# A change to a kernel

A Trainium2 kernel in raw Bass. Each change is traced through the code before it is run; then its result is given, and at the end why.

## The inputs

From the reference program:

~~~python
D_MODEL = 1024
BATCH = 1
SEQ = 256
DEPTH = 2
D_FF = 2816
EPS = 1e-6
NSA_HEADS = 8
NSA_KV_GROUPS = 2
HEAD_DIM = 64
NSA_WIDTH = NSA_HEADS * HEAD_DIM
KV_WIDTH = NSA_KV_GROUPS * HEAD_DIM
CMP_BLOCK = 32
CMP_STRIDE = 16
CMP_HIDDEN = 128
SLC_BLOCK = 64
RATIO = SLC_BLOCK // CMP_STRIDE
SLC_TOP_N = 16
WINDOW = 512
Q_BLOCK = 128
FORCE_BONUS = 1e4
CONV_WIDTH = 512
CONV_K = 3
IN_SIZES = (NSA_WIDTH, 3 * NSA_HEADS, KV_WIDTH, KV_WIDTH, KV_WIDTH, KV_WIDTH,
            KV_WIDTH, KV_WIDTH, CONV_WIDTH, CONV_WIDTH, CONV_WIDTH)
IN_COLS = sum(IN_SIZES)
IN_SPLITS = tuple(int(s) for s in np.cumsum(IN_SIZES)[:-1])
MIX_OUT = NSA_WIDTH + CONV_WIDTH
RWKV_HEAD = 64
RWKV_HEADS = D_MODEL // RWKV_HEAD
DECAY_LORA = 64
AAA_LORA = 64
GATE_LORA = 128
LNX_EPS = 64e-5
DEPTH_2 = 1
MEM_LEN = 256
SSD_HEADS = 16
SSD_HEAD_DIM = 64
SSD_INNER = SSD_HEADS * SSD_HEAD_DIM
SSD_GROUPS = 4
SSD_STATE = 128
SSD_CONV = 4
SSD_CHUNK = 128
ATT_HEADS = 16
ATT_HEAD_DIM = 64
KV_RANK = 256
def setup_inputs(seed=0):
    out = dict(first_inputs(seed))
    for name, value in second_inputs(seed + 1).items():
        if name != "x":
            out[name + "_2"] = value
    for name, value in third_inputs(seed + 2).items():
        if name != "x":
            out[name + "_3"] = value
    return out
def setup_inputs(seed=0):
    import zlib
    import numpy as np
    out = dict(_drawn_inputs(seed))
    spreads = {}
    factors = {'gla_b_gate_3': 3.42, 'gla_norm_3': 35.028, 'kv_norm_3': 23.006, 'swa_sinks_3': 64.0}
    for name, (base, spread) in spreads.items():
        noise = np.random.default_rng([zlib.crc32(name.encode()), seed]).standard_normal(out[name].shape)
        drawn = base * np.exp(spread * noise) if base else spread * noise
        out[name] = __import__('jax').numpy.asarray(drawn.astype(out[name].dtype))
    for name, factor in factors.items():
        out[name] = (out[name] * factor).astype(out[name].dtype)
    return out
~~~

## The kernel

This version passes the check below. Parts that the changes do not touch are left out, as marked.

~~~python
import itertools
from contextlib import ExitStack
import numpy as np
import concourse.bass as bass
from concourse import mybir
P = 128
D = 1024
FF = 2816
NF = FF // P
T1 = 256
T3 = 272
W3 = 320
# ... lines 13 to 84 left out
    cos, sin, turn = np.ones((P, T3), np.float32), np.zeros((P, T3), np.float32), np.zeros((P, P), np.float32)
# ... lines 86 to 110 left out
class Line:
    def __init__(self, e, own):
        self.e, self.own, self.n, self.top = e, own, 0, {}
    def wait_ge(self, h, v):
        if self.top.get(id(h), 0) < v:
            self.top[id(h)] = v
            self.e.wait_ge(h, v)
    def mark(self, inst):
        inst.then_inc(self.own, 1)
        self.n += 1
    def turn(self):
        self.wait_ge(self.own, self.n)
    def tt(self, o, a, b, op):
        return self.e.tensor_tensor(o, a, b, op)
# ... lines 125 to 130 left out
    def cp(self, o, a):
        return self.e.tensor_copy(o, a)
# ... lines 133 to 136 left out
    def act(self, o, a, f, **kw):
        return self.e.activation(o, a, f, **kw)
# ... lines 139 to 148 left out
class Weights:
    def __init__(self, K):
        self.K, self.units = K, []
# ... lines 152 to 158 left out
        self.his, self.before, self.last = [], [], {}
# ... lines 160 to 202 left out
    def lo_pool(self, pool, upto):
        for w in range(self.at_pool, min(upto, len(self.units))):
            if w % 3 == 2:
                self.low(pool, w).then_inc(self.cvp, 1)
            self.at_pool = w + 1
# ... lines 208 to 214 left out
class K:
# ... lines 216 to 220 left out
        self.W = Weights(self)
# ... lines 222 to 231 left out
        self.yT = p3(self.place("yT", 8 * T3)[0][:, :], 8)
        self.sq_, at = self.place("sq", 8 * T3)
        self.sq, self.sqR = p3(self.sq_[:, :], 8), {
            T1: self.even("sqr", at, 8, T1), T3: p3(self.alias("sqr3", at, 8 * T3)[:, :], 8)}
# ... lines 236 to 240 left out
        self.banks = ctx.enter_context(nc.psum_tensor("ps", [P, 8, 512], F32))
        self.ps = [self.banks[:, i, :] for i in range(8)]
        self.ident, self.ones = self.c("ident"), self.c("ones")
    def hold(self, pe, bank, n):
        for _ in range(n):
            pe.mm(self.ps[bank][:, 0:P], self.ident, self.ident)
# ... lines 247 to 274 left out
    def sig(self, name, n):
        b = self.count.get(name, 0)
        self.count[name] = b + n
        return Sig(self.sem(name), b, n)
# ... lines 279 to 300 left out
        self.K = K
# ... lines 302 to 305 left out
        K, W = self.K, self.K.W
# ... lines 307 to 323 left out
        K, late = self.K, self.asked
# ... lines 325 to 341 left out
        self.K, self.prev, self.ol = K, prev, K.sem("out")
    def pe(self, pe):
        pass
    def act(self, act):
        for k in range(8):
            self.prev.upd_act(act, k)
# ... lines 348 to 357 left out
class Norm:
    def __init__(self, K, T, mult, add, bank, sq=None):
        self.K, self.T, self.mult, self.add, self.bank = K, T, mult, add, bank
        self.sq = K.sq if sq is None else sq
        self.sum, self.var, self.rs, self.spr = [K.sig(n, 1) for n in ("nsum", "nvar", "nrs", "nspr")]
# ... lines 363 to 365 left out
    def sums(self, pe, parts, first=True, final=True):
        K, ps = self.K, self.K.ps[self.bank]
        last = len(parts) - 1
        for i, (k, ready) in enumerate(parts):
            pe.wait_ge(*ready)
            for m, c, n in tiles(self.T):
                t = pe.mm(ps[0:n, m:m + 1], self.sq[:, k, c:c + n], K.ones[:, 0:1], first and i == 0 and m == 0,
                          final and i == last, True)
        if final:
            t.then_inc(self.sum.h, 1)
    def variance(self, dve, over=None, then=None):
        ps = self.K.ps[self.bank]
# ... lines 378 to 395 left out
    def spread(self, pe):
        K = self.K
        pe.wait_ge(*self.rs(0))
        for m, c, n in tiles(self.T):
            t = pe.mm(self.out[:, c:c + n], self.r[0:n, m:m + 1].broadcast_to([n, P]), K.ident[0:n, 0:n])
# ... lines 401 to 425 stand in the diff
    def act(self, act):
        K, T = self.K, self.T
# ... lines 428 to 447 stand in the diff
    def x(self, k):
        return self.xu(k)
    def upd_act(self, act, k):
        pass
# ... lines 452 to 457 stand in the diff
        dve.tt(x, x, y, ALU.add).then_inc(self.xu.h, 1)
    def upd_pool(self, pool):
        pass
class LayerExit:
    def __init__(self, K, T, down, n, half):
        self.K, self.T, self.down, self.n = K, T, down, n
        self.f = 2.0 if half else 1.0
        self.norm = Norm(K, T, 1.0 / D, self.f * self.f * 1e-5, 6)
        self.y, self.mn, self.yc, self.ysq, self.pr = [
            K.sig(*a) for a in (("y", 8), ("mean", 1), ("yc", 8), ("ysq", 8), ("pair", 3))]
        self.yn, self.xa = K.sig("yn", 8), K.sig("xa", 8)
        self.mean = down.ps(2)
    def means(self, pe):
        K, T = self.K, self.T
        pe.wait_ge(*self.y(2))
        for k in range(8):
            pe.wait_ge(*self.y(k))
            t = pe.mm(self.mean[:, 0:T], K.ones, K.yT[:, k, 0:T], k == 0, k == 7)
        t.then_inc(self.mn.h, 1)
    def squares(self):
        return [(2 * i, self.pr(i)) for i in range(3)] + [(k, self.ysq(k)) for k in (6, 7)]
    def pe(self, pe):
        K = self.K
        self.means(pe)
        K.hold(pe, 3, 7)
        for part, first, final, n in ((0, True, False, 2), (1, False, False, 2), (2, False, False, 1), (3, False, False, 0),
                                      (4, False, True, 4)):
            self.norm.sums(pe, self.squares()[part:part + 1], first, final)
            K.hold(pe, 3, n)
        self.norm.spread(pe)
        K.hold(pe, 3, 6)
    def act(self, act):
        K, T = self.K, self.T
        K.W.hi(act, self.down.upto(5))
        for k in range(8):
            act.wait_ge(*self.yc(k))
            act.act(K.sq[:, k, 0:T], K.yT[:, k, 0:T], ACT.Square).then_inc(self.ysq.h, 1)
    def dve(self, dve):
        K, T = self.K, self.T
        for n in range(8):
            dve.wait_ge(*self.down.bank(n))
            dve.stt(K.yT[:, n, 0:T], K.xT[:, n, 0:T], ALPHA * self.f, self.down.ps(n)[:, 0:T],
# ... lines 500 to 504 left out
        for k in range(8):
            y = K.yT[:, k, 0:T]
            dve.stt(y, self.mean[:, 0:T], -1.0 / D, y, ALU.mult, ALU.add).then_inc(self.yc.h, 1)
            if k in (3, 5, 7):
                i = k - 3
                dve.wait_ge(*self.ysq(i + 1))
                dve.tt(K.sq[:, i, 0:T], K.sq[:, i, 0:T], K.sq[:, i + 1, 0:T], ALU.add).then_inc(self.pr.h, 1)
        self.norm.variance(dve)
    def pool(self, pool):
        self.K.W.lo_pool(pool, self.down.upto(5))
# ... lines 515 to 517 left out
    def upd_act(self, act, k):
        K, T = self.K, self.T
        act.wait_ge(*self.yn(k))
        act.act(K.xT[:, k, 0:T], K.yT[:, k, 0:T], ACT.Identity,
                bias=K.col(f"ln{self.n}_b_2", k)).then_inc(self.xa.h, 1)
    def upd_dve(self, dve, k):
        K, T = self.K, self.T
        dve.wait_ge(*self.norm.spr(0))
        y = K.yT[:, k, 0:T]
        dve.stt(y, y, K.col(f"ln{self.n}_g_2", k), self.norm.out, ALU.mult, ALU.mult).then_inc(self.yn.h, 1)
    def upd_pool(self, pool):
        pass
class Lazy:
    def __init__(self, K, T, prev, gain, j, kept=True, led=False, bank=4):
        self.K, self.T, self.prev, self.led = K, T, prev, led
# ... lines 533 to 539 stand in the diff
        self.start = isinstance(prev, Enter)
        self.var, self.after = K.small[:, 0:3], 4e-6
    def act(self, act):
        K, T = self.K, self.T
        if self.start:
            act.wait_ge(*K.enter.gains())
            for k in range(8):
                self.high(act, k)
            K.W.hi(act, 4)
            K.enter.all(act)
            for k in range(8):
                self.square(act, k)
            return
        self.prev.upd_act(act, 0)
        for k in range(8):
            if k < 7:
                self.prev.upd_act(act, k + 1)
            self.high(act, k)
            self.square(act, k)
    def high(self, act, k):
        act.wait_ge(*self.prev.x(k))
        act.act(self.X[0][:, k, 0:self.T], self.K.xT[:, k, 0:self.T], ACT.Copy, scale=self.gain(k)).then_inc(self.hh.h, 1)
    def square(self, act, k):
        act.act(self.K.sq[:, k, 0:self.T], self.K.xT[:, k, 0:self.T], ACT.Square).then_inc(self.sq.h, 1)
    def dve(self, dve):
        K, T = self.K, self.T
# ... lines 566 to 568 left out
        for k in range(8):
# ... lines 570 to 572 left out
            dve.wait_ge(*self.hh(k))
# ... lines 574 to 579 left out
    def low(self, dve, k):
        K, T = self.K, self.T
        dve.stt(self.X[1][:, k, 0:T], K.xT[:, k, 0:T], self.gain(k), self.X[0][:, k, 0:T].bitcast(F32),
# ... lines 583 to 591 stand in the diff
    def scale(self, act):
        act.wait_ge(*self.norm.spr(0))
        act.act(self.K.rstd[:, 2, 0:self.norm.T], self.norm.out, ACT.Copy).then_inc(self.rs.h, 1)
    def root(self, pool):
        self.norm.power(pool)
class Again(Lazy):
    def __init__(self, K, T, lead, gain, j):
        self.K, self.T, self.prev, self.lead = K, T, lead, lead
        self.X = K.X[T]
        self.gain = lambda k: K.col(gain, j * 8 + k)
        self.hh, self.hl, self.rs = [K.sig(*a) for a in (("hh", 8), ("hl", 8), ("rstd", 1))]
        self.norm, self.start = lead.entry.norm, False
    def act(self, act):
        for k in range(8):
            act.wait_ge(*self.lead.done(max(k, 1)))
            self.high(act, k)
        self.lead.empty(act)
    def dve(self, dve):
        for k in range(8):
            dve.wait_ge(*self.hh(k))
            self.low(dve, k)
        self.lead.entry.variance(dve)
    def pool(self, pool):
        pass
    def root(self, pool):
        self.lead.turned(pool, self.rs)
class Split:
    AHEAD = 3
    def __init__(self, K, T, prev):
        self.K, self.T, self.prev = K, T, prev
        self.hh, self.hl = K.sig("hh", 8), K.sig("hl", 8)
    def act(self, act):
        K, T = self.K, self.T
        self.prev.upd_act(act, 0)
        for k in range(8):
            if k < 7:
                self.prev.upd_act(act, k + 1)
            act.wait_ge(*self.prev.x(k))
            act.act(K.X[T][0][:, k, 0:T], K.xT[:, k, 0:T], ACT.Copy).then_inc(self.hh.h, 1)
    def dve(self, dve):
        K, T = self.K, self.T
        for k in range(self.AHEAD):
            self.prev.upd_dve(dve, k)
        for k in range(8):
# ... lines 636 to 638 left out
            dve.wait_ge(*self.hh(k))
            dve.tt(K.X[T][1][:, k, 0:T], K.xT[:, k, 0:T], K.X[T][0][:, k, 0:T].bitcast(F32),
                   ALU.subtract).then_inc(self.hl.h, 1)
    def pool(self, pool):
        self.prev.upd_pool(pool)
class Full:
    def __init__(self, K, T, prev, gain, j=0, parts=True):
        self.K, self.T, self.prev, self.parts = K, T, prev, parts
        self.gain = lambda k: K.col(gain, j * 8 + k)
        self.sq, self.wh = K.sig("sq", 8), K.sig("whole", 8)
        if parts:
            self.hh, self.hl = K.sig("hh", 8), K.sig("hl", 8)
        self.norm = Norm(K, T, 1.0 / D, 1e-6, 4)
    def pe(self, pe):
        for k in range(8):
            self.norm.sums(pe, [(k, self.sq(k))], k == 0, k == 7)
            self.K.hold(pe, 3, 4 if k == 7 else 2 if self.T == T1 else 1)
        self.norm.spread(pe)
        self.K.hold(pe, 3, 4)
    def act(self, act):
        K, T = self.K, self.T
        for k in range(8):
            self.prev.upd_act(act, k)
            act.wait_ge(*self.prev.x(k))
            act.act(K.sq[:, k, 0:T], K.xT[:, k, 0:T], ACT.Square).then_inc(self.sq.h, 1)
        for k in range(8 * self.parts):
            act.wait_ge(*self.wh(k))
            act.act(K.X[T][0][:, k, 0:T], K.sq[:, k, 0:T], ACT.Copy).then_inc(self.hh.h, 1)
    def dve(self, dve):
        K, T = self.K, self.T
# ... lines 669 to 672 left out
        for k in range(9):
            if k < 8:
                dve.wait_ge(*self.prev.x(k))
                dve.stt(K.sq[:, k, 0:T], K.xT[:, k, 0:T], self.gain(k), self.norm.out,
                        ALU.mult, ALU.mult).then_inc(self.wh.h, 1)
            if k and self.parts:
                dve.wait_ge(*self.hh(k - 1))
                dve.tt(K.X[T][1][:, k - 1, 0:T], K.sq[:, k - 1, 0:T], K.X[T][0][:, k - 1, 0:T].bitcast(F32),
                       ALU.subtract).then_inc(self.hl.h, 1)
# ... lines 682 to 684 left out
class Down:
    BANKS = (6, 7, 0, 1, 2, 3, 4, 5)
    def __init__(self, K, T, name, src, nk, ready, free=None, spare=()):
        self.K, self.T, self.src, self.nk, self.ready, self.free = K, T, src, nk, ready, free
        self.u = K.W.add(*[K.d[name][j] for j in range(nk)], spare=spare, at=range(nk - len(spare), nk))
        self.after = self.u + nk
# ... lines 691 to 697 stand in the diff
        return self.K.ps[self.BANKS[n]]
    def bank(self, n):
        return self.fin(n) if n < 7 else self.K.W.used(self.u + self.nk - 1)
    def pe(self, pe):
        K, T, nk = self.K, self.T, self.nk
        ends = nk > 8
        groups = [range(3)] * ends + [(k,) for k in range(3 * ends, nk - 3)] + [range(nk - 3, nk)]
        for ks in groups:
# ... lines 706 to 713 stand in the diff
                    w = [x[:, n * P:(n + 1) * P] for x in K.W.views(self.u + k)]
                    t = pe.mm3(self.ps(n)[:, 0:T], w, [x[:, k, 0:T] for x in self.src], k == 0, k == nk - 1)
                    if n == 7:
                        t.then_inc(K.W.done, 1)
                    elif k == nk - 1:
                        t.then_inc(self.fin.h, 1)
    def act(self, act):
        for k in range(self.nk - 3):
            self.K.W.hi(act, min(self.u + k + self.ahead, self.upto(3)))
    def dve(self, dve):
        for k in range(self.nk - 3):
            self.K.W.lo(dve, min(self.u + k + self.ahead, self.upto(3)))
    def pool(self, pool):
        for k in range(self.nk - 3):
            self.K.W.lo_pool(pool, min(self.u + k + self.ahead, self.upto(3)))
class Ffn:
    def __init__(self, K, T, wg, wu, wd, entry, exit_):
        self.K, self.T, self.entry = K, T, entry
        self.lazy = isinstance(entry, Lazy)
        self.lead = entry.lead if self.lazy else None
        self.u = K.W.add(*[K.d[n][j] for j in range(NF) for n in (wg, wu)], spare=K.spare[T], at=(5, 6, 7))
        self.sl, self.mul, self.hfh, self.hfl = [K.sig(n, NF) for n in ("silu", "hmul", "hfh", "hfl")]
        if self.lazy:
            self.gsc = K.sig("gsc", NF)
        self.down = Down(K, T, wd, K.hf[T], NF, self.hfl, lambda n: self.mul(NF - 4 + n // 2), K.spare[T])
        self.exit = exit_(self.down)
        self.next = len(K.W.units)
    def pair(self, j):
        i = j if j < 2 else (j + 1) % 4
        return self.K.ps[2 * i], self.K.ps[2 * i + 1]
    def firsts(self, pe, u, banks):
        K, T = self.K, self.T
        for k in range(8):
            pe.wait_ge(*self.entry.hh(k))
# ... lines 748 to 752 left out
            pe.wait_ge(*self.entry.hl(k))
# ... lines 754 to 758 left out
        K, T = self.K, self.T
# ... lines 760 to 763 left out
    def pe(self, pe):
        K, T = self.K, self.T
        lead = self.lead
        start = lead or self.lazy and self.entry.start
        if not start:
            self.firsts(pe, self.u, K.ps[0:4])
        for i, k in itertools.product(range(4 * bool(start)), range(8)):
            pe.wait_ge(*self.entry.hl(k))
            K.W.need(pe, self.u + i)
            t = pe.mm3(K.ps[i][:, 0:T], K.W.col(self.u + i, k), [x[:, k, 0:T] for x in K.X[T]], k == 0, k == 7)
            if k == 7:
                t.then_inc(K.W.done, 1)
                if lead:
                    lead.between(pe, i)
# ... lines 778 to 784 stand in the diff
            g, u = self.pair(j)
            self.unit(pe, self.u + 2 * j, g)
            if j == 2 and self.lazy:
                if lead:
# ... lines 789 to 792 left out
            if lead and j == 3:
                lead.values(pe)
            if lead and j == 4:
                lead.cleared(pe)
        self.down.pe(pe)
        self.exit.pe(pe)
    def act(self, act):
        K, T, W, u = self.K, self.T, self.K.W, self.u
        self.entry.act(act)
        W.hi(act, u + 8)
        if self.lazy:
            self.entry.scale(act)
        for j in range(NF):
            tmp = K.tmp[:, j % 4, 0:T]
            if j == 4 and self.lead:
                self.lead.kept(act)
            if self.lazy:
                act.wait_ge(*self.gsc(j))
                act.act(tmp, tmp, ACT.Silu).then_inc(self.sl.h, 1)
            else:
                act.wait_ge(*W.used(u + 2 * j))
                if j > 3:
                    act.wait_ge(*self.hfl(j - 4))
                act.act(tmp, self.pair(j)[0][:, 0:T], ACT.Silu).then_inc(self.sl.h, 1)
            W.hi(act, u + max(2 * j + 6, 8))
            act.wait_ge(*self.mul(j))
            act.act(K.hf[T][0][:, j, 0:T], tmp, ACT.Copy).then_inc(self.hfh.h, 1)
            W.hi(act, u + max(2 * j + 7, 9))
        self.down.act(act)
        self.exit.act(act)
        W.hi(act, self.next + 5)
    def dve(self, dve):
        K, T, W, u = self.K, self.T, self.K.W, self.u
        self.entry.dve(dve)
        W.lo(dve, u + 8)
        if self.lazy:
            dve.wait_ge(*self.entry.rs(0))
        for j in range(NF):
            tmp = K.tmp[:, j % 4, 0:T]
            g, up = self.pair(j)
            dve.wait_ge(*W.used(u + 2 * j))
            if self.lazy:
# ... lines 835 to 843 left out
            if j == 0 and self.lead:
                self.lead.keys(dve, self.entry.rs)
        self.down.dve(dve)
        self.exit.dve(dve)
        W.lo(dve, self.next + 5)
# ... lines 849 to 858 stand in the diff
            if j == 2 and u == 0:
                K.enter.tables(pool)
        self.down.pool(pool)
        self.exit.pool(pool)
        W.lo_pool(pool, self.next + 5)
class Evacs:
    def __init__(self, K, who):
        self.who = who
        self.by = {"A": K.sig("eva", who.count("A")), "D": K.sig("evd", who.count("D"))}
# ... lines 868 to 873 left out
        self.K, self.slot, self.loads = K, slot, loads
        self.name = f"par{slot}"
        K.count[self.name] = K.count.get(self.name, 0) + 16 * len(loads)
# ... lines 877 to 886 left out
    def lin(self, pe, u, ps, src, T, ready=None):
        W = self.K.W
# ... lines 889 to 895 left out
        W = self.K.W
# ... lines 897 to 907 left out
class Nsa(Mixer):
    def __init__(self, K, entry, exit_):
        K.begin()
        self.K, self.entry = K, entry
# ... lines 912 to 940 left out
        self.sc, self.mx, self.ex, self.pr, self.tr, self.pta, self.pv, self.oh, self.ol = [
            K.sig(n, 8) for n in ("scores", "rowmax", "exps", "probs", "turned", "pta", "pv", "oh", "ol")]
        self.down = Down(K, T1, "nsa_out", self.mix, 8, lambda k: self.ol(4 + k) if k < 4 else self.chl(k - 4), spare=spare)
# ... lines 944 to 950 left out
        K, W, ps, ev = self.K, self.K.W, self.K.ps, self.ev
# ... lines 952 to 1001 left out
        K = self.K
# ... lines 1003 to 1010 left out
    def scores(self, pe, w):
        K, m, u = self.K, w // 4, w % 4
        nk = P * (m + 1)
# ... lines 1014 to 1027 left out
        K = self.K
# ... lines 1029 to 1048 left out
    def turn(self, pe, w):
        K, m, u = self.K, w // 4, w % 4
        pe.wait_ge(*self.pr(w))
        if w:
            pe.wait_ge(*self.pta(w - 1))
        else:
            pe.wait_ge(*self.fc(3))
        K.hold(pe, 5, 2)
        for r in range(2):
            h, b = 2 * u + r, K.ps[5 + r]
            for x in range(2):
                for c in range(m + 1):
                    at = (x * (m + 1) + c) * P
                    t = pe.tr(b[:, at:at + P], self.S[:, h, x, c * P:(c + 1) * P], K.ident)
        t.then_inc(self.tr.h, 1)
    def values(self, pe, w):
        K, m, u = self.K, w // 4, w % 4
# ... lines 1066 to 1081 left out
        K, W, ps, ev = self.K, self.K.W, self.K.ps, self.ev
# ... lines 1083 to 1133 left out
    def exps(self, act, w):
        m, u = w // 4, w % 4
        nk = P * (m + 1)
# ... lines 1137 to 1152 left out
    def dve(self, dve):
        K, W, ps, ev = self.K, self.K.W, self.K.ps, self.ev
# ... lines 1155 to 1158 left out
        for j in range(22):
# ... lines 1160 to 1169 left out
            elif 12 <= j < 16:
                dve.cp(self.z[:, j - 12, 2:258], p[:, 0:T1]).then_inc(ev.h(j), 1)
            elif 16 <= j < 20:
                self.conv(dve, j - 16, p)
            elif j == 21:
                for m in range(2):
                    dve.cp(self.V[:, m, :], ps[m][:, 0:256]).then_inc(ev.h(20 + m), 1)
# ... lines 1177 to 1201 left out
        K = self.K
# ... lines 1203 to 1210 left out
        K = self.K
# ... lines 1212 to 1220 left out
        K, z, t = self.K, self.z, self.K.tmp[:, c, 0:T1]
# ... lines 1222 to 1239 left out
        K = self.K
# ... lines 1241 to 1266 left out
    def rowmax(self, dve, w):
        K, m, u = self.K, w // 4, w % 4
        nk = P * (m + 1)
# ... lines 1270 to 1280 left out
        dve.redneg(m22, self.S[:, 2 * u:2 * u + 2, :, 0:nk], ALU.max).then_inc(self.mx.h, 1)
    def probs(self, dve, w):
        m, u = w // 4, w % 4
        nk = P * (m + 1)
# ... lines 1285 to 1296 left out
        t.then_inc(self.pr.h, 1)
    def pool(self, pool):
        W = self.K.W
# ... lines 1300 to 1312 left out
class Rwkv(Mixer):
    C0 = float(np.exp(np.float64(-0.5)))
    EVERY, HOPS, NB, NS = 5, 23, 8, 5
    def __init__(self, K, entry, exit_):
        K.begin()
        self.K, self.entry = K, entry
# ... lines 1319 to 1328 left out
        W = 12288
# ... lines 1330 to 1334 left out
        hf, lf, y, sq, tmp = [flat(v) for v in (K.Hf, K.Lf, K.yT, K.sq, K.tmp)]
# ... lines 1336 to 1339 left out
        self.T = [s[:, 1536:2048].rearrange("p (i x c) -> p i x c", i=2, x=4) for s in slots]
# ... lines 1341 to 1353 left out
        self.xx, self.xt, self.hh, self.hl, self.xl = [
            sg(*a) for a in (("xx", 8), ("xmt", 24), ("xmh", 24), ("xml", 24), ("xlora", 3))]
# ... lines 1356 to 1358 left out
        self.kq, self.ks, self.kn, self.kr, self.kd, self.kp = [sg(*a) for a in (
            ("kk", 2), ("kksq", 2), ("kkn", 1), ("kkr", 1), ("keys", 2), ("keysp", 1))]
# ... lines 1361 to 1372 left out
        self.down = Down(K, T1, "l1_w_o", K.X[T1], 8, lambda q: self.tl(q // 2), spare=spare)
# ... lines 1374 to 1401 left out
    def project(self, pe, n, banks, more=None):
        K, W = self.K, self.K.W
        x = self.xm[n]
        for q in range(8):
            w = self.u + 8 * n + q
            W.need(pe, w)
            pe.wait_ge(*self.hl(8 * n + q))
# ... lines 1409 to 1421 left out
        K, ps = self.K, self.K.ps
# ... lines 1423 to 1459 left out
        K, ps = self.K, self.K.ps
# ... lines 1461 to 1601 left out
    def act(self, act):
        W = self.K.W
        self.entry.act(act)
        for n in range(16):
            self.mix_hi(act, n)
            W.hi(act, self.upto(n))
        self.evacs(act, 0, self.k)
        for n in range(16, 19):
            W.hi(act, self.upto(n))
        for q in range(8):
            self.mix_hi(act, 16 + q)
            W.hi(act, self.upto(19 + q))
            if q == 3:
                self.evacs(act, 1, self.r)
        for j, (w, f) in enumerate(((64, ACT.Tanh), (64, ACT.Copy), (128, ACT.Sigmoid))):
            act.wait_ge(*self.l1(j))
            act.act(self.lT[0:w, j, :], self.K.ps[j][0:w, 0:T1], f).then_inc(self.lt.h, 1)
        W.hi(act, self.u + 21)
        for e in range(8):
            j, m, h = 1 - e // 4, e // 2 % 2, e % 2
            act.wait_ge(*self.l2(e))
            act.act((self.lw, self.a)[j][:, m, h * 512:(h + 1) * 512], self.sbank(e)[:, :],
                    ACT.Sigmoid).then_inc(self.sg.h, 1)
            W.hi(act, self.u + e + 22)
            if e < 2:
                act.wait_ge(*self.kq(e))
                act.act(self.sc[:, e, :], self.kk[:, e, :], ACT.Square).then_inc(self.ks.h, 1)
            if e == 3:
                act.wait_ge(*self.kn(0))
                act.act(self.ss, self.ss, ACT.Sqrt).then_inc(self.kr.h, 1)
        self.evacs(act, 2, self.v)
        self.ticks(lambda i, s: self.act_hop(act, i, s))
        self.down.act(act)
        self.exit.act(act)
        W.hi(act, self.next + 5)
    def mix_hi(self, act, n):
# ... lines 1638 to 1641 left out
        act.act(self.xm[n // 8][0][:, q, 0:T1], self.K.tmp[:, q % 4, 0:T1], ACT.Copy).then_inc(self.hh.h, 1)
# ... lines 1643 to 1647 left out
        K, ps, C0 = self.K, self.K.ps, self.C0
# ... lines 1649 to 1691 left out
        K, W, T = self.K, self.K.W, T1
# ... lines 1693 to 1729 left out
        K, q = self.K, n % 8
# ... lines 1731 to 1734 left out
    def mix_lo(self, dve, n):
        K, q = self.K, n % 8
        hi, lo = self.xm[n // 8]
        dve.wait_ge(*self.xt(n))
        dve.wait_ge(*self.hh(n))
        dve.tt(lo[:, q, 0:T1], K.tmp[:, q % 4, 0:T1], hi[:, q, 0:T1].bitcast(F32),
               ALU.subtract).then_inc(self.hl.h, 1)
    def evac_dve(self, dve, n, dst):
        for m in range(2):
            dve.wait_ge(*self.projected(n, 2 * m))
            dve.cp(dst[:, m, 0:512], self.K.ps[4 * (n > 0) + 2 * m][:, :]).then_inc(self.ed.h, 1)
    def keys(self, dve):
        W = self.K.W
# ... lines 1748 to 1756 left out
        for m in range(2):
            W.lo(dve, self.u + 22 + m)
            dve.wait_ge(*self.ks(m))
# ... lines 1760 to 1780 left out
    def dve_hop(self, dve, i, s):
        K, ps = self.K, self.K.ps
        m, hg, cs = self.at(i)
        ln, sl = i % 2, i % self.NS
        T, M4 = self.T[sl], self.M4[sl]
# ... lines 1786 to 1803 left out
        elif s == 1:
            dve.wait_ge(*self.t0(i))
            dve.cp(self.BK[ln].rearrange("p i u t -> p (i u t)"), ps[1][:, :]).then_inc(self.bkd.h, 1)
# ... lines 1807 to 1874 left out
        W = self.K.W
# ... lines 1876 to 1896 left out
        K = self.K
# ... lines 1898 to 1945 left out
class Hybrid(Mixer):
    def __init__(self, K, entry, exit_):
        K.begin()
        K.hybrid = self
        self.K, self.entry = K, entry
# ... lines 1951 to 2007 left out
        self.s1, self.mx, self.ex, self.pr, self.tr, self.pta, self.pv, self.oh, self.ol = [
            K.sig(x, n) for x in ("scores", "rowmax", "exps", "probs", "turned", "pta", "pv", "oh", "ol")]
# ... lines 2010 to 2013 left out
        self.down = Down(K, T1, "w_out_2", self.mp, 8, self.ml, free=self.mm, spare=spare)
# ... lines 2015 to 2023 left out
        K, W, ps, ev = self.K, self.K.W, self.K.ps, self.ev
# ... lines 2025 to 2094 left out
        K, ps = self.K, self.K.ps
# ... lines 2096 to 2161 left out
        K = self.K
# ... lines 2163 to 2170 left out
        K = self.K
# ... lines 2172 to 2178 left out
        K = self.K
# ... lines 2180 to 2183 left out
    def index(self, pe, h):
        o = 64 * (h % 2)
        b = self.K.ps[6 + h % 2]
        if h > 1:
            pe.wait_ge(*self.ir(h - 2))
        for m in range(2):
            t = pe.mm(b[:, m * P:m * 256 + P], self.qi[o:o + 64, h // 2, m * P:(m + 1) * P],
                      self.ki[o:o + 64, 0:P * (m + 1)])
        t.then_inc(self.is_.h, 1)
    def up_k(self, pe):
        W, ps = self.K.W, self.K.ps
# ... lines 2195 to 2210 left out
        W, ps = self.K.W, self.K.ps
# ... lines 2212 to 2226 left out
    def scores(self, pe, w):
        K, m, u = self.K, w // 8, w % 8
        nk = P * (m + 1)
# ... lines 2230 to 2237 left out
    def turn(self, pe, w):
        K, m, u = self.K, w // 8, w % 8
        pe.wait_ge(*self.pr(w))
        if w > 1:
            pe.wait_ge(*self.pta(w - 2))
        else:
            pe.wait_ge(*self.uve(w))
        K.hold(pe, 4 + w % 2, 2 * (w > 5))
        for r in range(2):
            for c in range(m + 1):
                at = (r * (m + 1) + c) * P
                t = pe.tr(K.ps[4 + w % 2][:, at:at + P], self.S[:, w % 4, r, c * P:(c + 1) * P], K.ident)
        t.then_inc(self.tr.h, 1)
    def values(self, pe, w):
        K, m, u = self.K, w // 8, w % 8
# ... lines 2253 to 2263 left out
    def act(self, act):
        K, W, ps, ev = self.K, self.K.W, self.K.ps, self.ev
# ... lines 2266 to 2269 left out
        for j in range(43):
# ... lines 2271 to 2320 left out
            if 29 < j < 34:
                for q in (2 * (j - 30), 2 * (j - 30) + 1):
                    act.wait_ge(*self.yz(q))
                    act.act(K.sq[:, q, 0:T1], self.yss[:, q, :], ACT.Square).then_inc(self.yq.h, 1)
            if j == 34:
                act.wait_ge(*ev(33))
                act.act(K.yT[:, 0:2, 0:T1], self.cT, ACT.Square).then_inc(self.cq.h, 1)
# ... lines 2328 to 2393 left out
    def exps(self, act, w):
        nk = P * (w // 8 + 1)
# ... lines 2396 to 2401 left out
    def dve(self, dve):
        K, W, ps, ev = self.K, self.K.W, self.K.ps, self.ev
# ... lines 2404 to 2407 left out
        for j in range(43):
# ... lines 2409 to 2412 left out
            elif 32 <= j < 34:
                dve.wait_ge(*W.used(self.u + j))
                dve.cp(self.cT[:, j - 32, :], self.bank(j)[:, 0:T1]).then_inc(ev.h(j), 1)
# ... lines 2416 to 2419 left out
            if j == 9:
                dve.wait_ge(*self.cum(0))
                dve.cp(self.acs, ps[4][:, 0:32].rearrange("p (m h) -> p m h", m=2)).then_inc(self.acd.h, 1)
# ... lines 2423 to 2541 left out
        K = self.K
# ... lines 2543 to 2556 left out
        K, u, v = self.K, self.uu[:, j % 4, :], self.K.tmp[:, j % 4, 0:T1]
# ... lines 2558 to 2565 left out
        K, m, gr = self.K, n // 4, n % 4
# ... lines 2567 to 2576 left out
    def weigh(self, dve, h):
        dve.wait_ge(*self.ir(h))
        for m in range(2):
            nk = P * (m + 1)
# ... lines 2581 to 2588 left out
    def pick(self, dve):
        K = self.K
# ... lines 2591 to 2593 left out
        for m in range(2):
            nk = P * (m + 1)
# ... lines 2596 to 2618 left out
    def rowmax(self, dve, w):
        K, m, u = self.K, w // 8, w % 8
        nk = P * (m + 1)
# ... lines 2622 to 2633 left out
    def probs(self, dve, w):
        nk = P * (w // 8 + 1)
# ... lines 2636 to 2642 left out
        t.then_inc(self.pr.h, 1)
    def pool(self, pool):
        K, W = self.K, self.K.W
# ... lines 2646 to 2673 left out
class Mem(Mixer):
    def __init__(self, K, entry, exit_):
        K.begin()
        self.K, self.entry = K, entry
# ... lines 2678 to 2680 left out
        self.early = K.hybrid is not None and entry.prev is K.hybrid.exit
# ... lines 2682 to 2692 left out
        self.sc, self.mx, self.ex, self.pr, self.tr, self.pta, self.pv, self.oh, self.ol = [
            K.sig(x, 8) for x in ("scores", "rowmax", "exps", "probs", "turned", "pta", "pv", "oh", "ol")]
        self.down = Down(K, T1, "w_mo", K.X[T1], 8, lambda k: self.ol(k // 2 * 2 + 1), spare=spare)
# ... lines 2696 to 2700 left out
        K, W, ps, ev = self.K, self.K.W, self.K.ps, self.ev
# ... lines 2702 to 2747 left out
    def turn(self, pe, w):
        pe.wait_ge(*self.pr(w))
        if w > 1:
            pe.wait_ge(*self.pta(w - 2))
        for c in range(2):
            t = pe.tr(self.K.ps[w % 2][:, c * P:(c + 1) * P], self.S[:, w, c * P:(c + 1) * P], self.K.ident)
        t.then_inc(self.tr.h, 1)
# ... lines 2755 to 2764 left out
    def act(self, act):
        K, W, ps, ev = self.K, self.K.W, self.K.ps, self.ev
        if not self.early:
            self.early_act(act)
        for j in range(17):
            if j == 2:
                self.entry.act(act)
            if j < 16:
                act.wait_ge(*W.used(self.u + j))
                p = self.bank(j)[:, 0:T1]
                if j < 8:
                    t = act.act(self.kT[:, j, :], p, ACT.Copy)
                else:
                    t = act.act(self.qT[:, j - 8, :], p, ACT.Copy, scale=1.0 / 16)
                t.then_inc(ev.h(j), 1)
                W.hi(act, self.u + j + 6)
            if j > 9 and j % 2 == 0:
                for w in (j - 10, j - 9):
                    mx, den = self.st[w]
                    act.wait_ge(*self.mx(w))
                    act.act(self.S[:, w, :], ps[2 + w % 2][:, 0:T1], ACT.Exp, bias=mx, accum_out=den).then_inc(self.ex.h, 1)
        for w in range(8):
            act.wait_ge(*self.tr(w))
            act.act(self.PT[:, w], ps[w % 2][:, 0:T1].rearrange("p (c t) -> p c t", c=2), ACT.Copy).then_inc(self.pta.h, 1)
            W.hi(act, self.u + 16 + w + 6)
        for m in range(2):
            act.wait_ge(*(self.vf(1) if m == 0 else W.used(self.u + 23)))
            act.act(self.V[:, m, 512:1024], ps[5 + 2 * m][:, :], ACT.Copy).then_inc(self.va.h, 1)
        for w in range(8):
            h, m = w // 2, w % 2
            act.wait_ge(*self.pv(w))
            act.act(K.X[T1][0][:, 2 * h:2 * h + 2, m * P:(m + 1) * P], ps[w % 4][:, 0:T1].rearrange("p (i t) -> p i t", i=2),
                    ACT.Copy).then_inc(self.oh.h, 1)
        self.down.act(act)
        self.exit.act(act)
        W.hi(act, self.next + 5)
    def dve(self, dve):
# ... lines 2802 to 2820 left out
        for m in range(2):
            dve.wait_ge(*self.vf(2 * m))
            dve.cp(self.V[:, m, 0:512], ps[4 + 2 * m][:, :]).then_inc(self.ve.h, 1)
# ... lines 2824 to 2848 left out
    def probs(self, dve, w):
# ... lines 2850 to 2854 left out
        dve.ts(s, s, den, None, ALU.mult).then_inc(self.pr.h, 1)
# ... lines 2856 to 2868 left out
class Enter3:
# ... lines 2870 to 2881 left out
    def act(self, act):
        pass
    def dve(self, dve):
        K = self.K
        dve.wait_ge(*self.pm.have())
        dve.cp(K.xT[:, :, T1:T3], p3(self.pm.view(), 8)).then_inc(self.mc.h, 1)
# ... lines 2888 to 2903 left out
class Gla(Mixer):
# ... lines 2905 to 3028 left out
    def sums(self, pe, h):
        K = self.K
        pe.wait_ge(*self.oq(h))
        pe.wait_ge(*(self.ov(h - 1) if h else self.ac(3)))
        for i in range(2):
            for m, c, n in TILES:
                t = pe.mm(K.ps[2][0:n, 384 + m:385 + m], self.o2[:, i, c:c + n], K.ones[:, 0:1],
                          i == 0 and m == 0, i == 1, True)
        t.then_inc(self.osm.h, 1)
# ... lines 3038 to 3107 left out
    def dve(self, dve):
# ... lines 3109 to 3112 left out
        for j in range(24):
            if j in (6, 10):
                i = (j - 6) // 4
                dve.wait_ge(*self.vt(4 * i + 3))
                for m, n in ((1, P), (2, 16)):
                    dve.cp(self.v[0:n, m, 512 * i:512 * i + 512], ps[2 + m][0:n, :]).then_inc(self.vtp.h, 1)
# ... lines 3119 to 3133 left out
            if j == 1:
                dve.wait_ge(*self.lrm(0))
                dve.cp(self.lr[0:16, :], ps[6][0:16, 0:T]).then_inc(self.lrc.h, 1)
# ... lines 3137 to 3258 left out
class Shared(Mixer):
    def __init__(self, K, entry):
# ... lines 3261 to 3269 left out
        self.rope = Rope(K, 2, "sh", K.sig, T)
        self.kd, self.vf, self.tv, self.tc, self.ts, self.ke, self.v0, self.va = [K.sig("sh_" + n, c) for n, c in (
# ... lines 3272 to 3275 left out
    def pe(self, pe):
        K, W, T = self.K, self.K.W, T3
        for k in range(8):
            pe.wait_ge(*self.entry.hl(k))
# ... lines 3280 to 3282 left out
                if k == 7:
                    t.then_inc(W.done, 1)
            if k < 7:
# ... lines 3286 to 3292 stand in the diff
            self.K.enter.have(pe)
            for j in range(2):
                self.rope.pe(pe, j, self.fm[:, j, :], self.K.ps[4 + j])
# ... lines 3296 to 3307 left out
    def act(self, act):
        self.entry.act(act)
# ... lines 3310 to 3360 left out
class Swa(Mixer):
    SINK = (144, 159)
    def __init__(self, K, entry, exit_):
# ... lines 3364 to 3382 left out
        self.pad, self.snk = K.sig("sw_pad", 1), K.sig("sw_sink", 1)
        self.mn, self.mb = sg("sw_now", 8), sg("sw_back", 8)
        self.sc, self.mx, self.ex, self.pr, self.tr, self.pta, self.pv, self.oh, self.ol = [
            K.sig(x, 16) for x in ("scores", "rowmax", "exps", "probs", "turned", "pta", "pv", "oh", "ol")]
# ... lines 3387 to 3390 left out
    def row(self, w):
        return self.S[:, 304 * w:304 * w + 352]
    def two(self, x, stride, n):
        return x[:, 0:2 * stride].rearrange("p (r c) -> p r c", r=2)[:, :, 0:n]
# ... lines 3395 to 3401 stand in the diff
        self.entry.norm.spread(pe)
        for j in (2, 3):
            pe.wait_ge(*self.rope.t2(j - 2))
# ... lines 3405 to 3438 left out
    def turn(self, pe, w):
        b = self.K.ps[4]
        pe.wait_ge(*self.pr(w))
        if w:
            pe.wait_ge(*self.pta(w - 1))
        else:
            pe.wait_ge(*self.tb(0))
        self.K.hold(pe, 4, 2 if w > 8 else 1)
        for r in range(2):
            pe.tr(b[:, r * P:(r + 1) * P], self.row(w)[:, 176 * r:176 * r + P], self.K.ident)
        t = pe.tr(b[0:48, 256:384], self.row(w)[:, P:176], self.K.ident)
        t.then_inc(self.tr.h, 1)
# ... lines 3451 to 3473 left out
    def act(self, act):
        K, W, ps, T = self.K, self.K.W, self.K.ps, T1
        self.entry.act(act)
        for j in range(4):
            self.query(act, j, ps[j])
        for i in range(24):
            if i > 6 and i - 7 < 16:
                w = i - 7
                act.wait_ge(*self.pv(w))
                act.act(self.mix[0][:, w // 2, w % 2 * P:(w % 2 + 1) * P], self.out(w), ACT.Copy).then_inc(self.oh.h, 1)
            if 3 < i < 20:
                w = i - 4
                act.wait_ge(*self.tr(w))
                if w > 3:
                    act.wait_ge(*self.pv(w - 4))
                act.act(self.PT[:, w % 4, :], ps[4][:, 0:256], ACT.Copy)
                act.act(self.PM[0:48, w % 4, :], ps[4][0:48, 256:384], ACT.Copy).then_inc(self.pta.h, 1)
            if 0 < i < 17:
                self.exps(act, i - 1)
            if i % 2 and 4 < i < 12:
                self.query(act, (i + 3) // 2, ps[7])
        self.down.act(act)
        self.exit.act(act)
        W.hi(act, self.next + 5)
# ... lines 3498 to 3568 left out
    def probs(self, dve, w):
# ... lines 3570 to 3574 left out
        dve.tt(s, s, bc(den, 144), ALU.mult).then_inc(self.pr.h, 1)
# ... lines 3576 to 3780 left out
~~~

## The check

Each version is built for the chip and then run in the instruction-level simulator with its race detector on. The run must end, and the outputs must be finite and agree with the reference within bounds. A version can fail by a data race, a semaphore race, a deadlock, NaN or inf, wrong values, a read of memory that it has not written, or a refusal by the build. The simulator fills memory that was never written with NaN and refuses most reads of bytes that still belong to an earlier tile.

## Change 1, to the kernel above

~~~diff
--- before.py
+++ after.py
@@ -401,25 +401,19 @@
         t.then_inc(self.spr.h, 1)
 class RmsExit:
     BANK = 6
+    COPIED = (3, 5)
     def __init__(self, K, T, down, gain, j, half, over=None, sq=None):
         self.K, self.T, self.down, self.over = K, T, down, over
         self.sq = K.sq if sq is None else sq
         self.gain = lambda k: K.col(gain, j * 8 + k)
         f = 4.0 if half else 1.0
         self.norm = Norm(K, T, f / D, f * 1e-6, self.BANK, self.sq)
-        self.y, self.ysq, self.pr, self.xu = [K.sig(*a) for a in (("y", 8), ("ysq", 8), ("pair", 3), ("xu", 8))]
-        down.early = self.early
-    def early(self, pe, n):
-        if n == 6:
-            pe.wait_ge(*self.y(0))
-            self.norm.sums(pe, [(0, self.pr(0))], True, False)
-        if n == 7:
-            self.norm.sums(pe, [(2, self.pr(1))], False, False)
+        self.y, self.ya, self.ysq, self.pr, self.xu = [
+            K.sig(*a) for a in (("y", 6), ("ycopy", 2), ("ysq", 8), ("pair", 1), ("xu", 8))]
     def pe(self, pe):
         K, more = self.K, self.T == T3
-        self.norm.sums(pe, [(4, self.pr(2))], False, False)
-        K.hold(pe, 3, 1)
-        self.norm.sums(pe, [(6, self.ysq(6)), (7, self.ysq(7))], False, True)
+        pe.wait_ge(*self.y(0))
+        self.norm.sums(pe, [(0, self.pr(0)), (7, self.ysq(7))])
         K.hold(pe, 3, 6 if more else 4)
         self.norm.spread(pe)
         K.hold(pe, 3, 5)
@@ -428,20 +422,34 @@
         for n in range(8):
             act.wait_ge(*self.down.bank(n))
             act.act(self.sq[:, n, 0:T], self.down.ps(n)[:, 0:T], ACT.Square).then_inc(self.ysq.h, 1)
+            if n in self.COPIED:
+                act.act(K.yT[:, n, 0:T], self.down.ps(n)[:, 0:T], ACT.Copy).then_inc(self.ya.h, 1)
             if n in (1, 4):
                 self.K.W.hi(act, self.down.upto(4 + n // 4))
+    def added(self, dve, k, j):
+        T = self.T
+        return dve.tt(self.sq[:, k, 0:T], self.sq[:, k, 0:T], self.sq[:, j, 0:T], ALU.add)
     def dve(self, dve):
         K, T = self.K, self.T
         for n in range(8):
             if n == 6:
+                dve.wait_ge(*self.ysq(6))
+                dve.turn()
+                self.added(dve, 0, 6).then_inc(self.pr.h, 1)
                 self.norm.variance(dve, self.over)
             dve.wait_ge(*self.ysq(n))
-            dve.cp(K.yT[:, n, 0:T], self.down.ps(n)[:, 0:T]).then_inc(self.y.h, 1)
             if n in (1, 3, 5):
-                k = n - 1
-                dve.tt(self.sq[:, k, 0:T], self.sq[:, k, 0:T], self.sq[:, k + 1, 0:T], ALU.add).then_inc(self.pr.h, 1)
+                dve.mark(self.added(dve, n - 1, n))
+            if n == 3:
+                dve.turn()
+                dve.mark(self.added(dve, 0, 2))
+            if n not in self.COPIED:
+                dve.cp(K.yT[:, n, 0:T], self.down.ps(n)[:, 0:T]).then_inc(self.y.h, 1)
             if n in (2, 4):
                 self.K.W.lo(dve, self.down.upto(3 + n // 2))
+            if n == 5:
+                dve.turn()
+                dve.mark(self.added(dve, 0, 4))
     def pool(self, pool):
         self.K.W.lo_pool(pool, self.down.upto(5))
         self.norm.power(pool)
@@ -452,6 +460,8 @@
     def upd_dve(self, dve, k):
         K, T = self.K, self.T
         dve.wait_ge(*self.norm.spr(0))
+        if k in self.COPIED:
+            dve.wait_ge(*self.ya(self.COPIED.index(k)))
         x, y = K.xT[:, k, 0:T], K.yT[:, k, 0:T]
         dve.mark(dve.stt(y, y, self.gain(k), self.norm.out, ALU.mult, ALU.mult))
         dve.turn()
@@ -533,7 +543,7 @@
         self.X = K.X["kv" if led else T]
         self.lead = None
         self.gain = lambda k: K.col(gain, j * 8 + k)
-        self.hh, self.hl, self.sq, self.pr = [K.sig(*a) for a in (("hh", 8), ("hl", 8), ("sq", 8), ("pair", 4))]
+        self.hh, self.hl, self.sq, self.pr = [K.sig(*a) for a in (("hh", 8), ("hl", 8), ("sq", 8), ("pair", 1))]
         if kept:
             self.rs = K.sig("rstd", 1)
         self.norm = Norm(K, T, 1.0 / D, 1e-6, bank)
@@ -583,9 +593,15 @@
                 ALU.mult, ALU.subtract).then_inc(self.hl.h, 1)
     def variance(self, dve):
         K, T = self.K, self.T
-        for k in (0, 2, 4, 6):
-            dve.wait_ge(*self.sq(k + 1))
-            dve.tt(K.sq[:, k, 0:T], K.sq[:, k, 0:T], K.sq[:, k + 1, 0:T], ALU.add).then_inc(self.pr.h, 1)
+        for k, j in ((0, 1), (2, 3), (4, 5), (0, 2), (6, 7), (4, 6), (0, 4)):
+            if j % 2:
+                dve.wait_ge(*self.sq(j))
+            else:
+                dve.turn()
+            t = dve.tt(K.sq[:, k, 0:T], K.sq[:, k, 0:T], K.sq[:, j, 0:T], ALU.add)
+            if (k, j) != (0, 4):
+                dve.mark(t)
+        t.then_inc(self.pr.h, 1)
         self.norm.variance(dve, then=(self.var, self.after))
     def pool(self, pool):
         self.prev.upd_pool(pool)
@@ -691,7 +707,6 @@
         self.ahead = 6 + len(spare)
         self.reach = self.after + (5 if spare else 2)
         self.fin = K.sig("down", 7)
-        self.early = None
     def upto(self, n):
         return min(self.after + n, self.reach)
     def ps(self, n):
@@ -706,8 +721,6 @@
             for n in range(8):
                 if self.free and ks[0] == 0:
                     pe.wait_ge(*self.free(n))
-                if self.early and ks[-1] == nk - 1:
-                    self.early(pe, n)
                 for k in ks:
                     K.W.need(pe, self.u + k)
                     pe.wait_ge(*self.ready(k))
@@ -778,7 +791,7 @@
         if start:
             K.enter.all(pe)
         if self.lazy and not lead:
-            self.entry.norm.sums(pe, [(2 * i, self.entry.pr(i)) for i in range(4)])
+            self.entry.norm.sums(pe, [(0, self.entry.pr(0))])
         for j in range(2, NF):
             if j > 2:
                 pe.wait_ge(*self.mul({3: 0, 4: 1, 5: 1}.get(j, j - 4)))
@@ -849,10 +862,13 @@
     def pool(self, pool):
         K, W, u = self.K, self.K.W, self.u
         self.entry.pool(pool)
-        W.lo_pool(pool, u + 8)
+        W.lo_pool(pool, u + 5)
         if u == 0:
             K.enter.all(pool)
-        if self.lazy:
+        if self.lazy and not self.lead:
+            self.entry.root(pool)
+        W.lo_pool(pool, u + 8)
+        if self.lead:
             self.entry.root(pool)
         for j in range(NF):
             W.lo_pool(pool, u + max(2 * j + 7, 9))
@@ -3286,7 +3302,7 @@
                 t.then_inc(self.kd.h, 1)
     def between(self, pe, i):
         if i == 0:
-            self.entry.norm.sums(pe, [(2 * i, self.entry.pr(i)) for i in range(4)])
+            self.entry.norm.sums(pe, [(0, self.entry.pr(0))])
         if i == 1:
             self.entry.norm.spread(pe)
         if i == 2:
@@ -3395,7 +3411,7 @@
     def pe(self, pe):
         K, ps, T = self.K, self.K.ps, T1
         self.first(pe, self.u, ps[0:4], K.X[T], T, self.entry.hh, self.entry.hl)
-        self.entry.norm.sums(pe, [(2 * i, self.entry.pr(i)) for i in range(4)])
+        self.entry.norm.sums(pe, [(0, self.entry.pr(0))])
         K.enter.have(pe)
         for j in range(2):
             self.rope.pe(pe, j, self.qs[:, j, :], self.product(j))
~~~

### Trace

1. The hunks in diff order.
 - RmsExit init and `pe`: signals become `y` 6, `ycopy` 2, `ysq` 8, `pair` 1. The `early` sums vanish. PE sums slots 0 and 7 of `sq` into bank 6.
 - RmsExit `act`/`dve`: ACT copies banks n=3 and n=5 into `yT`. DVE builds the sum of slots 0..6 in `sq[0]`.
 - `upd_dve`: waits on `ya` for k=3, 5.
 - Lazy: `pair` 1, with a seven-add tree in `variance`.
 - Down: `early` and its call are removed.
 - Ffn `pe`, Shared `between`, Swa `pe`: one summed part, slot 0.
 - Ffn `pool`: `root` moves ahead of units u+5..u+7 when there is no lead.

2. RmsExit counts. The DVE copies where `n not in self.COPIED`: n = 0, 1, 2, 4, 6, 7, six `y` increments. ACT gives two `ya` increments. `pr` gets one, from `self.added(dve, 0, 6).then_inc(self.pr.h, 1)`. `sig` advances the base by exactly these numbers, so the next user of "y" or "pair" (LayerExit has 8 and 3) starts at a matching base. Each name is incremented only by DVE here, and "ycopy" only by ACT. The counts balance.

3. The RmsExit tree by hand.
 - n=0: wait `ysq(0)`, copy.
 - n=1: `sq0 += sq1`, marked.
 - n=2: copy only.
 - n=3: `sq2 += sq3`, marked; `turn`; `sq0 += sq2`, marked.
 - n=4: copy only.
 - n=5: `sq4 += sq5`, marked; `turn`; `sq0 += sq4`, marked.
 - n=6: `ysq(6)`, `turn`, `sq0 += sq6`, `pr`.
 Slot 0 holds squares 0..6, and PE adds slot 7 behind `ysq(7)`. All eight enter once. The Trainium skill warns that a same-engine read after write on VectorE is not safe by itself. Does each dependent add have a wait? `sq0` from n=1 is covered by the turn at n=3, `sq0` from n=3 by the turn at n=5, and the last by `dve.turn()` at n=6. Every one is covered.

4. Can the exit block? DVE enters `norm.variance` before copying n=6 and 7. Variance needs the PE sum, which needs `y(0)`, `pr(0)` and `ysq(7)`. The first two are issued earlier on DVE. `ysq(7)` comes from ACT after `down.bank(7)`, and neither ACT's squares nor its two copies wait on DVE. PE reaches `exit.pe` only after `down.pe`, whose last group no longer contains an exit wait. The `W.hi` and `W.lo` calls keep their arguments. No cycle appears.

5. PSUM sharing. Down banks are `(6, 7, 0, 1, 2, 3, 4, 5)`, so n=3 is bank 1, n=5 is bank 3 and n=0 is bank 6. ACT and DVE in one bank would collide, but for n=3 and 5 only ACT reads, and elsewhere DVE waits `ysq(n)` before its copy. PE then writes bank 6: ACT's read of n=0 finished before DVE's copy, and `pe.wait_ge(*self.y(0))` covers the copy itself.
 `K.hold(pe, 3, ...)` overwrites bank 3 after the sums. Has ACT's copy of n=5 ended? It is ahead of the squares of 6 and 7 on ACT, and PE has waited `ysq(7)`. The Trainium skill gives ScalarE a strict FIFO queue; the code also relies on this shape where `pta` is carried only by the second of two ACT copies in Swa. The wait therefore covers bank 3, and bank 1 as well.

6. Who writes `yT[3]` and `yT[5]`, and who had them? ACT's write follows `down.bank(n)`. A preceding RmsExit read those slots on DVE before `xu(k)`, and the entry's ACT loop waits `self.prev.x(k)` for every k before this unit's down projection. A preceding LayerExit reads them in ACT's own `upd_act`. Mixers that use `yT` as scratch are mostly left out; their uses that feed the projection end before its matmuls, but scratch reads outside that chain cannot be judged from the printed lines.
 The reader in `upd_dve` waits `self.ya(self.COPIED.index(k))`: index 0 for k=3, index 1 for k=5, in ACT's increment order. The copies of n=6 and 7 come after variance. Their first reader at k=6 follows the turns of k=0..5, whose marks lie behind those copies on DVE. That closes too.

7. Lazy tree: (0,1), (2,3), (4,5) wait `sq(1)`, `sq(3)`, `sq(5)`; (0,2) turns; (6,7) waits `sq(7)`; (4,6) turns; (0,4) turns. After them sq0 = 0..3 plus 4..7. The first six are marked, and the last increments `pr` once. ACT raises `sq` in k order, so `sq(1)` includes square 0. The final add is unmarked, but only PE reads its result, behind `pr(0)`. `Again.dve` calls the same method on `lead.entry`, whose `pair` count is also 1.

8. `Norm.sums` with one part. For T1: m=0 has start and stop true; m=1 has start false and stop true. Does m=1 add onto old data? The start at m=0 clears the written bits over the bank in the quadrants touched. Both writes span 128 partitions, so m=1's column is clear and is overwritten. For T3 the third tile, 16 rows, is inside quadrant 0, also cleared. The old form likewise opened m=1 without start. The stop flag changes nothing in hardware according to the Trainium skill. Whether and how a group closed at m=0 is checked is not printed; the last argument `True` is the same as in the RmsExit form, and in `Full` only the final part has stop. The sum increment sits on the last matmul. This gives right values.

9. Pool reorder in Ffn. Without a lead: `lo_pool(u+5)`, then `root`, then `lo_pool(u+8)`. `root` needs DVE's variance, which needs PE's sum, issued after units u..u+3. Those need Pool's low parts for indices below u+4, and `lo_pool(u+5)` covers u..u+4. Unit u+4 at j=2 is covered as well. Does u+5 stand before anything that `root` needs? The sum is before the `j` loop, so no.
 At u=0: Pool lows unit 2, whose high part is in `K.W.hi(act, 4)`, then `K.enter.all(pool)`, then root. Unit 5's high part comes from `W.hi(act, u + 8)` after `entry.act`, and no ACT step before that needs root. The squares that variance needs are in `entry.act`. ACT's highs for u+5..u+7 do not stand before the sum, so a delay of Pool's lows cannot hold back PE's first four units. With a lead the order is the old one, since `lead` is set only for a lazy entry. A cycle is not found.

10. Reuse of `sq` by the next entry's squares: ACT waits `prev.x(k)`, which follows `spr`, which follows PE's sums and all of DVE's adds. In Lazy, DVE's adds wait for those squares. The removed parts at slots 2, 4 and 6 had no other PE reader printed. Uses of `entry.pr(i)` with i>0 do not remain in the printed lines: Ffn, Shared and Swa are all altered. `down.early` has no printed reader left; `Mem.early` is its own attribute.

11. Operands: the ACT copy reads fp32 PSUM and writes SBUF `yT`, legal for ScalarE. `added` is a VectorE add of two SBUF inputs that start on the same partition. No buffer grows.

12. Weighing. No fault survives. The riskiest new access is ACT's copy of bank 3 into `yT[5]`, against PE's hold in bank 3 and DVE's read of `yT[5]`. The first is closed by PE's wait on `ysq(7)`, the second by `dve.wait_ge(*self.ya(self.COPIED.index(k)))`. What remains is the scratch use of `yT` in mixer lines left out. The forecast is that the version passes.

Verdict before the run: it passes the check (chance of passing: 86 in 100).

### Result

The version passed the check. It also gave the right result on a Trainium2 chip.

## Why change 1 passed

A near version deadlocked:

~~~text
DeadlockException: Deadlock detected!
simulate(): machine quiescent with 53 timeline(s) still parked — deadlock:
  core 0 I-13610: parked on SemWait { wait: SyncWait { sync_type: semaphore, id: 125, ant_name: Some("s_nvar"), wait_mode: sem_ge_imm, wait_value: Some(1), wait_reg: None }, receive_overhead_ns: 35 }
  core 0 I-138: parked on SemWait { wait: SyncWait { sync_type: semaphore, id: 111, ant_name: Some("s_wdone"), wait_mode: sem_ge_imm, wait_value: Some(3), wait_reg: None }, receive_overhead_ns: 0 }
[cut]
~~~

From that version to this one:

~~~diff
--- before.py
+++ after.py
@@ -863,4 +863,5 @@
         K, W, u = self.K, self.K.W, self.u
         self.entry.pool(pool)
+        W.lo_pool(pool, u + 5)
         if u == 0:
             K.enter.all(pool)
~~~

The likeliest break is the Pool order in `Ffn.pool`, where `self.entry.root(pool)` now comes before `W.lo_pool(pool, u + 8)`. `root` calls `norm.power`, which needs DVE's variance. That needs PE's sum, which a lazy entry without a lead issues only after units `u` to `u+3`. Pool itself makes the low part of every unit with `w % 3 == 2`. The rule, from the code, is that Pool must issue the lows for those four units before it waits on what follows them. `W.lo_pool(pool, u + 5)` does this, covering up to `u+4`.

The near version lacked only that line. Its message shows one timeline parked on `s_nvar` at 1, likely Pool in `root`, and one parked on `s_wdone` at 3. The value 1 fits the first norm. With u = 0 the missing low is that of unit 2: PE cannot finish it, so `W.done` stays below 3. The sum, the variance and the root then never come. Which engine held the `s_wdone` wait is not named.

Elsewhere, dependent DVE adds are separated by `dve.turn()`, `upd_dve` waits on `ya` for slots 3 and 5, and PE's wait on `ysq(7)` stands after ACT's copies.

The trace in hindsight. Step 9 decided it: it found that the sum needs the lows below `u+4` and that `lo_pool(u+5)` supplies them, which is the cycle the near version ran into. Step 12 ranked the copy of bank 3 as the riskiest access, yet the near run shows the Pool order was at least as fragile. Step 5 took a strict FIFO queue on ScalarE as completion order; the skill page states the queue only. Step 6 left mixer scratch in `yT` open, and step 8 left open how a group closed at m=0 is treated. The result settles both for this build and these inputs.

To carry over. When an engine that also prepares weights gets a wait moved ahead of part of that preparation, list the units the awaited result consumes, and check that this engine's share of them is issued before the wait.
